# A change to a kernel

A Trainium2 kernel in raw Bass for eight cores. Each change is traced through the code before it is run; then its result is given, and at the end why.

## The inputs

From the reference program:

~~~python
D_MODEL = 2048
BATCH = 8
SEQ = 2048
DEPTH = 2
GATE_WIDTH = D_MODEL
SB_WIDTH = D_MODEL // 2
SB_HEAD_DIM = 128
SB_HEADS = SB_WIDTH // SB_HEAD_DIM
SB_BLOCK = 128
POOL_WIDTH = D_MODEL - SB_WIDTH
POOL_WINDOWS = (2, 4, 8, 16)
POOL_GROUPS = len(POOL_WINDOWS)
POOL_GROUP_DIM = POOL_WIDTH // POOL_GROUPS
EVEN_IN = 3 * SB_WIDTH + POOL_WIDTH + GATE_WIDTH
SCONV_WIDTH = D_MODEL // 2
SCONV_K = 3
CONF_WIDTH = D_MODEL - SCONV_WIDTH
CONF_K = 31
ODD_IN = 3 * SCONV_WIDTH + 2 * CONF_WIDTH + GATE_WIDTH
N_EVEN = (DEPTH + 1) // 2
N_ODD = DEPTH // 2
EPS = 1e-6
kernel_name = "hybrid_stickbreak_pool_shortconv_conformer"
def setup_inputs(seed: int = 0) -> dict:
    key = jax.random.key(seed)
    ks = jax.random.split(key, 20)
    f32 = jnp.float32
    nrm = lambda k, shape, s: jax.random.normal(k, shape, f32) * s
    return {
        "x": jax.random.normal(ks[0], (BATCH, SEQ, D_MODEL), f32),
        "ln_pre_even": 1.0 + nrm(ks[1], (N_EVEN, D_MODEL), 0.05),
        "w_in_even": nrm(ks[2], (N_EVEN, D_MODEL, EVEN_IN), D_MODEL ** -0.5),
        "pool_w": nrm(ks[3], (N_EVEN, POOL_GROUPS, POOL_GROUP_DIM, POOL_GROUP_DIM), POOL_GROUP_DIM ** -0.5),
        "pool_scale": 1.0 + nrm(ks[4], (N_EVEN, POOL_WIDTH), 0.1),
        "w_out_even": nrm(ks[5], (N_EVEN, D_MODEL, D_MODEL), D_MODEL ** -0.5),
        "ln_post_even": 1.0 + nrm(ks[6], (N_EVEN, D_MODEL), 0.05),
        "ln_pre_odd": 1.0 + nrm(ks[7], (N_ODD, D_MODEL), 0.05),
        "w_in_odd": nrm(ks[8], (N_ODD, D_MODEL, ODD_IN), D_MODEL ** -0.5),
        "sconv_w": nrm(ks[9], (N_ODD, SCONV_K, SCONV_WIDTH), SCONV_K ** -0.5),
        "dconv_w": nrm(ks[10], (N_ODD, CONF_K, CONF_WIDTH), CONF_K ** -0.5),
        "dconv_b": nrm(ks[11], (N_ODD, CONF_WIDTH), 0.02),
        "cnorm_g": 1.0 + nrm(ks[12], (N_ODD, CONF_WIDTH), 0.05),
        "cnorm_b": nrm(ks[13], (N_ODD, CONF_WIDTH), 0.02),
        "w_out_odd": nrm(ks[14], (N_ODD, D_MODEL, D_MODEL), D_MODEL ** -0.5),
        "ln_post_odd": 1.0 + nrm(ks[15], (N_ODD, D_MODEL), 0.05),
    }
~~~

## The kernel

This version passes the check below. Parts that the changes do not touch are left out, as marked.

~~~python
import numpy as np
from contextlib import ExitStack
import concourse.bass as bass
import concourse.mybir as mybir
from concourse.bass_utils import run_bass_kernel_spmd
F32 = mybir.dt.float32
BF16 = mybir.dt.bfloat16
F32R = mybir.dt.float32r
AF = mybir.ActivationFunctionType
ALU = mybir.AluOpType
S = 2048
D = 2048
EPS = 1e-6
QSCALE = float(1.0 / np.sqrt(128.0))
POOL_WINDOWS = (2, 4, 8, 16)
NEG = -1.0e30
class Tok:
    __slots__ = ("sem", "sid", "val")
    def __init__(self, sem, sid, val):
        self.sem, self.sid, self.val = sem, sid, val
class Chan:
    __slots__ = ("sem", "sid", "cnt")
    def __init__(self, sem, sid):
        self.sem, self.sid, self.cnt = sem, sid, 0
class Buf:
    __slots__ = ("w", "r", "old", "kids")
    def __init__(self, old=()):
        self.w = None
        self.r = {}
        self.old = list(old)
        self.kids = []
    def sub(self):
        b = Buf([self])
        self.kids.append(b)
        return b
class Eng:
    def __init__(self, h, sem, sid):
        self.h, self.sem, self.sid = h, sem, sid
        self.n = 0
        self.seen = {}
    def wait(self, tok):
        if tok is None:
            return
        if self.seen.get(tok.sid, 0) >= tok.val:
            return
        self.seen[tok.sid] = tok.val
        self.h.wait_ge(tok.sem, tok.val)
class K:
# ... lines 49 to 55 left out
        self.sp = self._eng("sp", nc.sync)
# ... lines 57 to 59 left out
    def new_sem(self, name):
        sem = self.st.enter_context(self.nc.semaphore(name))
        self._sid += 1
        return sem, self._sid
    def _eng(self, name, h):
        sem, sid = self.new_sem("s_" + name)
        return Eng(h, sem, sid)
    def chan(self):
        return Chan(*self.new_sem("d%d" % (self._sid + 1)))
    def place(self, name, shape, dt, off, nbytes):
        t = self.nc.alloc_sbuf_tensor_at(name, shape, dt, offset=off)
        lo, hi = off, off + nbytes
        b = Buf([o for l, h, o in self.places if l < hi and lo < h])
        self.places.append((lo, hi, b))
        return t, b
    def _old(self, eng, b):
        for o in b.old:
            if o.w is None and o.old:
                self._old(eng, o)
            for x in [o] + o.kids:
                eng.wait(x.w)
                for t in x.r.values():
                    eng.wait(t)
    def _deps(self, eng, reads, writes):
        for b in reads:
            eng.wait(b.w)
        for b in writes:
            if b.w is None:
                self._old(eng, b)
            eng.wait(b.w)
            for t in b.r.values():
                eng.wait(t)
    def _reg(self, tok, reads, writes):
        for b in reads:
            b.r[tok.sid] = tok
        for b in writes:
            b.w = tok
            b.r = {}
    def op(self, eng, fns, reads=(), writes=()):
        self._deps(eng, reads, writes)
        if not isinstance(fns, (list, tuple)):
            fns = [fns]
        ins = None
        for fn in fns:
            ins = fn()
        eng.n += 1
        ins.then_inc(eng.sem, 1)
        tok = Tok(eng.sem, eng.sid, eng.n)
        self._reg(tok, reads, writes)
        return tok
    def dma(self, eng, pairs, chan, reads=(), writes=()):
        self._deps(eng, reads, writes)
        if chan.cnt:
            eng.wait(Tok(chan.sem, chan.sid, chan.cnt))
        for out, in_ in pairs:
            chan.cnt += 16
            eng.h.dma_start(out=out, in_=in_).then_inc(chan.sem, 16)
        tok = Tok(chan.sem, chan.sid, chan.cnt)
        self.dma_last[chan.sid] = tok
        self._reg(tok, reads, writes)
        return tok
    def fence(self):
        toks = [Tok(e.sem, e.sid, e.n) for e in self.engs if e.n > 0] + list(self.dma_last.values())
        for e in self.engs:
            for t in toks:
                e.wait(t)
def build(layers=(0, 1)):
    nc = bass.Bass("TRN2", target_bir_lowering=False)
    def din(name, shape, dt=F32):
        return nc.dram_tensor(name, shape, dt, kind="ExternalInput").ap()
    x_in = din("x", [S, D])
    out_d = nc.dram_tensor("out", [S, D], F32, kind="ExternalOutput").ap()
    x1_d = nc.dram_tensor("x1s", [S, D], F32, kind="Internal").ap()
# ... lines 133 to 137 left out
    w1c = din("w1c", [8, 16, 128, 256])
    w1g = din("w1g", [8, 16, 128, 128])
    w1s = din("w1s", [8, 16, 128, 512])
    w1o = din("w1o", [4, 16, 128, 512])
# ... lines 142 to 145 left out
    with ExitStack() as st:
        k = K(nc, st)
        pe, act, dve, pool, sp = k.pe, k.act, k.dve, k.pool, k.sp
        T, A, V, G = nc.tensor, nc.scalar, nc.vector, nc.gpsimd
        MUL, ADD, SUB = ALU.mult, ALU.add, ALU.subtract
        BASE = 16512
        pos = {"c": BASE}
        def const(name, cols, dt, size):
            t = nc.alloc_sbuf_tensor_at(name, [128, cols], dt, offset=pos["c"])
            pos["c"] += (cols * size + 31) // 32 * 32
            return t
# ... lines 157 to 160 left out
        bones = const("bones", 128, F32, 4)
# ... lines 162 to 165 left out
        AB = R1o + 65536
        assert AB + 79200 <= 229344, AB
        cb_, fmb, epsb = Buf(), Buf(), Buf()
        R0 = nc.alloc_sbuf_tensor_at("R0", [128, 16, 2048], BF16, offset=R0o)
        R1 = nc.alloc_sbuf_tensor_at("R1", [128, 16, 2048], BF16, offset=R1o)
        Rc = nc.alloc_sbuf_tensor_at("Rc", [128, 32, 512], F32, offset=R0o)
        Ry = nc.alloc_sbuf_tensor_at("Ry", [128, 16, 2048], BF16, offset=R0o)
        banks = [st.enter_context(nc.psum_tensor("ps%d" % i, [128, 512], F32))[:, :] for i in range(8)]
        bankb = [Buf() for _ in range(8)]
        uid = {"n": 0}
        def place(name, shape, dt, off):
            size = 2 if dt == BF16 else 4
            n = size
            for s_ in shape[1:]:
                n *= s_
            uid["n"] += 1
            assert off + n <= 79200, (name, off + n)
            return k.place("%s_%d" % (name, uid["n"]), shape, dt, AB + off, n)
        psc = fm[:, 0:8]
        def swv(c, kk):
            return fm[:, 8 + c * 3 + kk: 9 + c * 3 + kk]
        def dbv(g):
            return fm[:, 32 + g:33 + g]
        def cgv(g):
            return fm[:, 64 + g:65 + g]
        def cbv(g):
            return fm[:, 96 + g:97 + g]
        invc = fm[:, 128:192]
        chs = k.chan()
        cst, cstb = place("cst", [128, 416], F32, 77024)
        k.dma(sp, [(cst[:], cst_d)], chs, writes=[cstb])
        k.dma(sp, [(fm[:], fm_d)], k.chan(), writes=[fmb])
        k.op(dve, lambda: V.tensor_copy(out=identb[:], in_=cst[:, 0:128]), reads=[cstb], writes=[cb_])
        k.op(dve, lambda: V.tensor_copy(out=negm[:], in_=cst[:, 128:256]), reads=[cstb], writes=[cb_])
        k.op(dve, lambda: V.tensor_copy(out=bones[:].bitcast(F32R), in_=cst[:, 256:384]), reads=[cstb], writes=[cb_])
        k.op(dve, lambda: V.tensor_copy(out=id32[:], in_=cst[:, 384:416]), reads=[cstb], writes=[cb_])
        k.op(dve, lambda: V.memset(epsc[:], EPS), writes=[epsb])
        onesR = bones[:].bitcast(F32R)
        nb = {"n": 0}
        def next_bank(lo, hi):
            b = lo + nb["n"] % (hi - lo)
            nb["n"] += 1
            return b
        def wview(src):
            return src.rearrange("dc p c -> p dc c")
        def proj(b, w, wb, c0, rhs, rb, lo, n=512):
            fns = [lambda dc=dc: T.matmul(banks[b][:, 0:n], lhsT=w[:, dc, c0:c0 + 128], rhs=rhs[:, dc, lo:lo + n],
                                          start=(dc == 0), stop=(dc == 15)) for dc in range(16)]
            k.op(pe, fns, reads=[wb] + rb, writes=[bankb[b]])
        def rstd_of(ss, dst, b):
            k.op(act, lambda: A.activation(out=dst, in_=ss, func=AF.Sqrt, scale=1.0 / D, bias=epsc[:, 0:1]),
                 reads=[b, epsb], writes=[b])
            k.op(dve, lambda: V.reciprocal(out=dst, in_=dst), reads=[b], writes=[b])
        def tr_evac(xn, xnb, dst, i, dstb, b0, b1):
            for hf, (bk, eng) in enumerate(((b0, act), (b1, dve))):
                pv = banks[bk].bitcast(BF16)
# ... lines 222 to 233 left out
        h1b = [[Buf(), Buf()] for _ in range(16)]
        def tgb(hb, tg):
            return [x for i in range(tg * 4, tg * 4 + 4) for x in hb[i]]
        yb = [[Buf() for _ in range(4)] for _ in range(16)]
        def y0(c, lo, hi):
            return R1[:, c, lo:hi]
        wgs = [place("wg", [128, 16, 512], BF16, 16384 * j) for j in range(2)]
# ... lines 241 to 245 left out
        gch = k.chan()
        def gate_load(b, t, tb, ch, pieces=1, after=None):
            if pieces == 1:
                k.dma(pool, [(t[:, :, 0:512], wview(w0g[b]))], ch, writes=[tb])
        def gate_unit(b, t, tb, cc, tg, bk):
            c = b * 4 + cc
            proj(bk, t, tb, cc * 128, R0, tgb(h0b, tg), tg * 512)
            k.op(act, lambda: A.activation(out=y0(c, tg * 512, (tg + 1) * 512), in_=banks[bk], func=AF.Silu),
                 reads=[bankb[bk]], writes=[yb[c][tg]])
# ... lines 255 to 257 left out
        def st_load(n):
            i = 15 - n
            t, tb = xt[n % 3]
            k.dma(sp, [(t[:], x_in[i * 128:(i + 1) * 128, :])], xc[n % 3], writes=[tb])
            if n == 0:
                k.dma(sp, [(gpre[:], gb_d[0])], gch, writes=[gpreb])
# ... lines 264 to 276 left out
        for p_ in range(4):
            pool.wait(xt[min(p_, 2)][1].w)
            k.dma(pool, [(wg0[:, p_ * 4:p_ * 4 + 4, :], w0g[0][p_ * 4:p_ * 4 + 4].rearrange("dc p c -> p dc c"))],
                  wpc[p_], writes=[wpb[p_]])
# ... lines 281 to 311 left out
        def wh_load(h):
            k.dma(pool, [(wh[h % 2][0][:], wview(w0h[h]))], whc[h % 2], writes=[wh[h % 2][1]])
# ... lines 314 to 337 left out
        def pj_bank():
            b = 6 + pj["n"] % 2
            pj["n"] += 1
            return b
        def pe_raw(fns, reads, writes):
            k._deps(pe, reads, writes)
            for fn in fns:
                fn()
        def head_units(h):
            P = h % 2
# ... lines 348 to 425 left out
        def s_t(s):
            n, bt = s["n"], 3 + s["id"] % 2
            a, ab = At[s["id"] % 4]
            at, atb = ATt[s["id"] % 4]
            fns = [lambda q=q: T.matmul(banks[bt][:, q * 128:(q + 1) * 128], lhsT=a[:, q * 128:(q + 1) * 128],
                                        rhs=identb[:], start=True, stop=True) for q in range(n // 128)]
            k.op(pe, fns, reads=[ab, cb_], writes=[bankb[bt]])
            k.op(act, lambda: A.activation(out=at[:, 0:n], in_=banks[bt][:, 0:n], func=AF.Copy),
                 reads=[bankb[bt]], writes=[atb])
# ... lines 435 to 458 left out
                    def g3_unit(cc, tg):
                        gate_unit(3, g3["t"], g3["b"], cc, tg, pj_bank())
# ... lines 461 to 490 left out
        U = [[place("U", [128, 528], F32, 2112 * (2 * c + j)) for j in range(2)] for c in range(4)]
# ... lines 492 to 496 left out
        wob = [None] * 4
# ... lines 498 to 544 left out
        for pas in range(2):
# ... lines 546 to 551 left out
            for tg in (3, 2, 1, 0):
                for gi in (2 * pas, 2 * pas + 1):
# ... lines 554 to 558 left out
                    if len(pend) > 1:
                        pool_lin(*pend.pop(0))
                if pas == 1 and tg > 0:
                    b = 4 - tg
                    wob[b] = [Buf(tgb(h0b, tg))]
                    k.dma(pool, [(R0[:, :, tg * 512:(tg + 1) * 512], wview(w0o[b]))], woch[b], writes=wob[b])
        pool_lin(*pend.pop(0))
        def wo0(dg, fc):
            if dg == 0:
                return blk0[fc // 8][0][:, fc % 8, :]
            tg = 4 - dg
            return R0[:, fc, tg * 512:(tg + 1) * 512]
        def out_phase(xin, xinb, ysrc, ybufs, wo, wob, gp, gpb, xrs, xrc, tmps, nbk, dst_d, dstb, stc, nxt=None):
            pend_n = []
            for n in range(16):
                i = 15 - n
                tg = i // 4
                xr, xrb = xrs[n % len(xrs)]
                k.dma(sp, [(xr[:], xin[i * 128:(i + 1) * 128, :])], xrc[n % len(xrs)],
                      reads=([xinb[i]] if xinb is not None else []), writes=[xrb])
                sb4 = Buf()
                s4 = stat[:, 32 + 4 * (n % 4):36 + 4 * (n % 4)]
                bks = []
                for dg in range(4):
                    bk = next_bank(0, nbk)
                    bks.append(bk)
                    fns = [lambda fc=fc: T.matmul(banks[bk], lhsT=ysrc(fc, i * 128, (i + 1) * 128), rhs=wo(dg, fc),
                                                  start=(fc == 0), stop=(fc == 15)) for fc in range(16)]
                    k.op(pe, fns, reads=ybufs(tg) + wob[dg], writes=[bankb[bk]])
                    tmp, tmpb = tmps[dg % 2]
                    k.op(act, lambda: A.activation(out=tmp[:], in_=banks[bk], func=AF.Square,
                                                   accum_out=s4[:, dg:dg + 1]),
                         reads=[bankb[bk], stc[n % 4]], writes=[tmpb, sb4])
                    if nxt is not None and dg == 1 and len(pend_n) > 1:
                        pend_n.pop(0)()
                rs = stat[:, 64 + 2 * (n % 4):65 + 2 * (n % 4)]
                k.op(dve, lambda: V.tensor_reduce(out=rs, in_=s4, axis=mybir.AxisListType.X, op=ADD),
                     reads=[sb4, stc[n % 4]], writes=[sb4])
                rstd_of(rs, rs, sb4)
                for dg in range(4):
                    bk = bks[dg]
                    tmp, tmpb = tmps[dg % 2]
                    sl = slice(dg * 512, (dg + 1) * 512)
                    k.op(dve, lambda: V.scalar_tensor_tensor(out=tmp[:], in0=banks[bk], scalar=rs, in1=gp[:, sl],
                                                             op0=MUL, op1=MUL),
                         reads=[bankb[bk], sb4, gpb], writes=[tmpb])
                    k.op(pool, lambda: G.tensor_tensor(out=xr[:, sl], in0=xr[:, sl], in1=tmp[:], op=ADD),
                         reads=[xrb, tmpb], writes=[xrb])
                stc[n % 4] = sb4
                k.dma(sp, [(dst_d[i * 128:(i + 1) * 128, :], xr[:])], xrc[n % len(xrs)], reads=[xrb],
                      writes=([dstb[i]] if dstb is not None else []))
                if nxt is not None:
                    pend_n.append(nxt(n, i, xr, xrb))
            for f in pend_n:
                f()
        stc = [Buf() for _ in range(4)]
        x1b = [Buf() for _ in range(16)]
        gpre1, gpre1b = place("gpre", [128, 2048], F32, 36928)
        k.dma(sp, [(gpre1[:], gb_d[2])], gch, writes=[gpre1b])
        xrs = [place("xr", [128, 2048], F32, 8192 * j) for j in range(2)]
        xn1 = [place("xn", [128, 2048], BF16, 16384 + 4096 * j) for j in range(2)]
        tmps = [place("tmp", [128, 512], F32, 73792 + 2048 * j) for j in range(2)]
        w1cs = [place("w1c", [128, 16, 256], BF16, 45120), None]
        w1cc = [k.chan(), k.chan()]
        k.dma(pool, [(w1cs[0][0][:], wview(w1c[0]))], w1cc[0], writes=[w1cs[0][1]])
        for i in range(16):
            for hf in range(2):
                h1b[i][hf] = Buf([yb[c][i // 4] for c in range(16)])
        def next_norm(n, i, xr, xrb):
            xnt, xnb = xn1[n % 2]
            b = Buf()
# ... lines 630 to 632 left out
            rstd_of(ss, rs, b)
            k.op(dve, lambda: V.scalar_tensor_tensor(out=xnt[:], in0=xr[:], scalar=rs, in1=gpre1[:], op0=MUL, op1=MUL),
                 reads=[xrb, b, gpre1b], writes=[xnb])
            return lambda: tr_evac(xnt, xnb, R1, i, h1b, 6, 7)
        if layers == (0,):
            out_phase(x_in, None, y0, lambda tg: [yb[c][tg] for c in range(16)], wo0, wob, gpost, gpostb, xrs,
                      [k.chan(), k.chan()], tmps, 6, out_d, None, stc)
            k.fence()
            return nc
        out_phase(x_in, None, y0, lambda tg: [yb[c][tg] for c in range(16)], wo0, wob, gpost, gpostb, xrs,
                  [k.chan(), k.chan()], tmps, 6, x1_d, x1b, stc, nxt=next_norm)
        allwo = [b for l in wob for b in l]
        Rcb = [Buf(allwo) for _ in range(32)]
        w1cs[1] = place("w1c", [128, 16, 256], BF16, 57408)
        Zt = [[place("Z", [128, 520], F32, 2080 * (4 * j + g)) for g in range(4)] for j in range(2)]
        wt, wtb = place("wt", [128, 1152], F32, 25856)
        Wd = [place("Wd", [128, 1152], F32, o) for o in (16640, 21248, 38656)]
        dt_, dtb = place("dt", [128, 4, 512], F32, 65600)
        sig = [place("sig", [128, 512], F32, 73792 + 2048 * j) for j in range(2)]
        cps = [place("cp", [128, 512], F32, 30464 + 2048 * j) for j in range(2)]
        sqs = [place("sq", [128, 512], F32, 34560 + 2048 * j) for j in range(2)]
        zch = [k.chan(), k.chan()]
        dbuf = [dtb.sub() for _ in range(4)]
        def w1c_load(c):
            k.dma(pool, [(w1cs[c % 2][0][:], wview(w1c[c]))], w1cc[c % 2], writes=[w1cs[c % 2][1]])
        w1c_load(1)
        k.dma(sp, [(wt[:], wt_d)], k.chan(), writes=[wtb])
        for j in range(2):
            for g in range(4):
                k.op(dve, lambda: V.memset(Zt[j][g][0][:, 512:520], 0.0), writes=[Zt[j][g][1]])
        ab = {"n": 0}
        def stage_a(c):
            w, wb = w1cs[c % 2]
            for tg in (3, 2, 1, 0):
                b1, b2 = ab["n"] % 4, (ab["n"] + 1) % 4
                ab["n"] += 2
                sg, sgb = sig[tg % 2]
                proj(b1, w, wb, 128, R1, tgb(h1b, tg), tg * 512)
                k.op(act, lambda: A.activation(out=sg[:], in_=banks[b1], func=AF.Sigmoid), reads=[bankb[b1]],
                     writes=[sgb])
                proj(b2, w, wb, 0, R1, tgb(h1b, tg), tg * 512)
                k.op(dve, lambda: V.tensor_tensor(
                    out=dt_[:, :, tg * 128:(tg + 1) * 128].bitcast(F32R),
                    in0=banks[b2].rearrange("p (u j) -> p j u", j=4),
                    in1=sg[:].rearrange("p (u j) -> p j u", j=4), op=MUL),
                    reads=[bankb[b2], sgb], writes=[dbuf[tg]])
            if c + 2 < 8:
                w1c_load(c + 2)
            pairs, zb = [], []
            for g in range(4):
                z, b = Zt[c % 2][g]
                zb.append(b)
                for j in range(4):
                    pairs.append((z[32 * j:32 * j + 32, 0:512], dt_[32 * g:32 * g + 32, j, :]))
            k.dma(sp, pairs, zch[c % 2], reads=dbuf, writes=zb)
        def build_w(gg):
            w, wb = Wd[gg % 3]
            k.op(dve, lambda: V.tensor_tensor(
                out=w[:].rearrange("p (a c) -> p a c", c=32).bitcast(F32R),
                in0=id32[:].unsqueeze(1).broadcast_to([128, 36, 32]),
                in1=wt[:, gg * 36:gg * 36 + 36].unsqueeze(2).broadcast_to([128, 36, 32]), op=MUL),
                reads=[cb_, wtb], writes=[wb])
        def stage_conv(c):
            for g in range(4):
                gg = 4 * c + g
                w, wb = Wd[gg % 3]
                z, zb = Zt[c % 2][g]
                bk = 4 + gg % 2
                build_w(gg)
                fns = [lambda du=du: T.matmul(banks[bk], lhsT=w[:, du * 128:(du + 1) * 128].bitcast(F32R),
                                              rhs=z[:, du:du + 512].bitcast(F32R), start=(du == 0), stop=(du == 8))
                       for du in range(9)]
                k.op(pe, fns, reads=[wb, zb], writes=[bankb[bk]])
                k.op(act, lambda: A.activation(out=Rc[:, gg, :], in_=banks[bk], func=AF.Identity, bias=dbv(gg)),
                     reads=[bankb[bk], fmb], writes=[Rcb[gg]])
                cp, cpb = cps[gg % 2]
                sq, sqb = sqs[gg % 2]
                k.op(dve, lambda: V.tensor_copy(out=cp[:].bitcast(F32R), in_=Rc[:, gg, :]), reads=[Rcb[gg]],
                     writes=[cpb])
                k.op(act, lambda: A.activation(out=sq[:].bitcast(F32R), in_=Rc[:, gg, :], func=AF.Square),
                     reads=[Rcb[gg]], writes=[sqb])
                if stq:
                    stq.pop(0)()
                stq.append(lambda gg=gg, cp=cp, cpb=cpb, sq=sq, sqb=sqb: stats(gg, cp, cpb, sq, sqb))
        stq = []
        def stats(gg, cp, cpb, sq, sqb):
            k.op(pe, lambda: T.matmul(banks[6], lhsT=onesR, rhs=cp[:].bitcast(F32R), start=(gg == 0),
                                      stop=(gg == 31)), reads=[cb_, cpb], writes=[bankb[6]])
            k.op(pe, lambda: T.matmul(banks[7], lhsT=onesR, rhs=sq[:].bitcast(F32R), start=(gg == 0),
                                      stop=(gg == 31)), reads=[cb_, sqb], writes=[bankb[7]])
        for c in range(8):
            stage_a(c)
            if c > 0:
                stage_conv(c - 1)
        wgo = (45120, 49216, 53312)
        wg1 = [place("wg1", [128, 16, 128], BF16, o) for o in wgo]
        wg1c = [k.chan() for _ in range(3)]
        def wg1_load(c):
            k.dma(pool, [(wg1[c % 3][0][:], wview(w1g[c]))], wg1c[c % 3], writes=[wg1[c % 3][1]])
        for c in range(3):
            wg1_load(c)
        gs = [place("gs", [128, 2048], F32, o) for o in (57408, 65600, 32800)]
        gsb = [[gs[j][1].sub() for _ in range(4)] for j in range(3)]
        def gate1(c, lo, hi):
            for tg in (3, 2, 1, 0):
                bk = next_bank(lo, hi)
                proj(bk, wg1[c % 3][0], wg1[c % 3][1], 0, R1, tgb(h1b, tg), tg * 512)
                k.op(act, lambda: A.activation(out=gs[c % 3][0][:, tg * 512:(tg + 1) * 512], in_=banks[bk],
                                               func=AF.Silu), reads=[bankb[bk]], writes=[gsb[c % 3][tg]])
            if c + 3 < 8:
                wg1_load(c + 3)
        gate1(0, 0, 4)
        stage_conv(7)
        stq.pop(0)()
        mean, meanb = place("mean", [128, 512], F32, 73792)
        rstd, rstdb = place("rstd", [128, 512], F32, 75840)
        k.op(act, lambda: A.activation(out=mean[:], in_=banks[6], func=AF.Copy), reads=[bankb[6]], writes=[meanb])
        k.op(dve, lambda: V.tensor_tensor(out=rstd[:], in0=mean[:], in1=mean[:], op=MUL), reads=[meanb],
             writes=[rstdb])
        k.op(dve, lambda: V.scalar_tensor_tensor(out=rstd[:], in0=banks[7], scalar=EPS, in1=rstd[:], op0=ADD,
                                                 op1=SUB), reads=[bankb[7], rstdb], writes=[rstdb])
        k.op(act, lambda: A.activation(out=rstd[:], in_=rstd[:], func=AF.Sqrt), reads=[rstdb], writes=[rstdb])
        k.op(dve, lambda: V.reciprocal(out=rstd[:], in_=rstd[:]), reads=[rstdb], writes=[rstdb])
        yp = [place("yp", [128, 4, 512], F32, o) for o in (16416, 24608)]
        ypc = [k.chan(), k.chan()]
        w1ss = [place("w1s", [128, 16, 512], BF16, 0), None]
        w1sc = [k.chan(), k.chan()]
        k.dma(pool, [(w1ss[0][0][:], wview(w1s[0]))], w1sc[0], writes=[w1ss[0][1]])
        yab = [Buf() for _ in range(8)]
        ybb = [[Buf() for _ in range(4)] for _ in range(8)]
        def ln_chunk(c):
            for g in range(4):
                gg = 4 * c + g
                r = Rc[:, gg, :]
                k.op(dve, lambda: V.tensor_tensor(out=r, in0=r, in1=mean[:], op=SUB), reads=[meanb, Rcb[gg]],
                     writes=[Rcb[gg]])
                k.op(dve, lambda: V.tensor_tensor(out=r, in0=r, in1=rstd[:], op=MUL), reads=[rstdb, Rcb[gg]],
                     writes=[Rcb[gg]])
                k.op(act, lambda: A.activation(out=r, in_=r, func=AF.Silu, scale=cgv(gg), bias=cbv(gg)),
                     reads=[Rcb[gg], fmb], writes=[Rcb[gg]])
            y, ypb = yp[c % 2]
            pairs = [(y[32 * g:32 * g + 32, r, :], Rc[32 * r:32 * r + 32, 4 * c + g, :])
                     for g in range(4) for r in range(4)]
            k.dma(sp, pairs, ypc[c % 2], reads=[Rcb[4 * c + g] for g in range(4)], writes=[ypb])
            o = Ry[:, 2 * c, :].rearrange("p (u r) -> p u r", r=4)
            g_ = gs[c % 3][0][:].rearrange("p (u r) -> p u r", r=4)
            yab[c].old = [Rcb[4 * c + g] for g in range(4)]
            for tg in range(4):
                ybb[c][tg].old = [Rcb[4 * c + g] for g in range(4)]
            k.op(dve, lambda: V.tensor_tensor(out=o, in0=y[:].rearrange("p r u -> p u r"), in1=g_, op=MUL),
                 reads=[ypb] + gsb[c % 3], writes=[yab[c]])
        ln_chunk(0)
        for c in range(1, 8):
            gate1(c, 0, 6)
            ln_chunk(c)
        w1ss[1] = place("w1s", [128, 16, 512], BF16, 16416)
        def w1s_load(c):
            k.dma(pool, [(w1ss[c % 2][0][:], wview(w1s[c]))], w1sc[c % 2], writes=[w1ss[c % 2][1]])
        w1s_load(1)
        Tt, Ttb_ = place("Tt", [128, 2056], F32, 32800)
        Ttb = [Ttb_.sub() for _ in range(5)]
        acc = [place("acc", [128, 512], F32, 41024 + 2048 * j) for j in range(2)]
        bcs = [place("bcs", [128, 512], F32, 45120 + 2048 * j) for j in range(2)]
        hct = [place("hct", [128, 512], F32, 49216 + 2048 * j) for j in range(2)]
        sgt = [place("sgt", [128, 512], F32, 53312 + 2048 * j) for j in range(2)]
        k.op(dve, lambda: V.memset(Tt[:, 2048:2056], 0.0), writes=[Ttb[4]])
        w1ob = [None] * 4
        w1oc = [k.chan() for _ in range(4)]
        w1ot = [None] * 4
        un = {"n": 0}
        for c in range(8):
            w, wb = w1ss[c % 2]
            if c == 6:
                w1ot[0] = place("wo1", [128, 16, 512], BF16, 57408)
                w1ob[0] = [w1ot[0][1]]
                k.dma(pool, [(w1ot[0][0][:], wview(w1o[0]))], w1oc[0], writes=w1ob[0])
            if c == 7:
                w1ot[1] = place("wo1", [128, 16, 512], BF16, 0)
                w1ob[1] = [w1ot[1][1]]
                k.dma(pool, [(w1ot[1][0][:], wview(w1o[1]))], w1oc[1], writes=w1ob[1])
            for tg in (3, 2, 1, 0):
                p_ = un["n"] % 2
                un["n"] += 1
                lo = tg * 512
                rb = tgb(h1b, tg)
                (sg, sgb), (bc, bcb), (hh, hhb), (ac, acb) = sgt[p_], bcs[p_], hct[p_], acc[p_]
                bk = next_bank(0, 8)
                proj(bk, w, wb, 384, R1, rb, lo)
# ... lines 821 to 823 left out
                proj(bk2, w, wb, 128, R1, rb, lo)
                k.op(dve, lambda: V.tensor_tensor(out=bc[:], in0=banks[bk2], in1=sg[:], op=MUL),
                     reads=[bankb[bk2], sgb], writes=[bcb])
                bk3 = next_bank(0, 8)
                proj(bk3, w, wb, 0, R1, rb, lo)
                k.op(act, lambda: A.activation(out=hh[:], in_=banks[bk3], func=AF.Copy), reads=[bankb[bk3]],
                     writes=[hhb])
                bk4 = next_bank(0, 8)
                proj(bk4, w, wb, 256, R1, rb, lo)
                k.op(dve, lambda: V.tensor_tensor(out=Tt[:, lo:lo + 512], in0=banks[bk4], in1=hh[:], op=MUL),
                     reads=[bankb[bk4], hhb], writes=[Ttb[tg]])
                k.op(dve, lambda: V.tensor_scalar(out=ac[:], in0=Tt[:, lo:lo + 512], scalar1=swv(c, 2), scalar2=None,
                                                  op0=MUL), reads=[Ttb[tg], fmb], writes=[acb])
                for sh, kk in ((1, 1), (2, 0)):
                    k.op(dve, lambda: V.scalar_tensor_tensor(out=ac[:], in0=Tt[:, lo + sh:lo + sh + 512],
                                                             scalar=swv(c, kk), in1=ac[:], op0=MUL, op1=ADD),
                         reads=[Ttb[tg], Ttb[tg + 1], fmb, acb], writes=[acb])
                k.op(dve, lambda: V.tensor_tensor(out=Ry[:, 2 * c + 1, lo:lo + 512], in0=ac[:], in1=bc[:], op=MUL),
                     reads=[acb, bcb], writes=[ybb[c][tg]])
                if c == 7 and tg >= 2:
                    b = 5 - tg
                    w1ob[b] = [Buf(tgb(h1b, tg))]
                    k.dma(pool, [(R1[:, :, lo:lo + 512], wview(w1o[b]))], w1oc[b], writes=w1ob[b])
            if c + 2 < 8:
                w1s_load(c + 2)
        def wo1(dg, fc):
            if dg < 2:
                return w1ot[dg][0][:, fc, :]
            tg = 5 - dg
            return R1[:, fc, tg * 512:(tg + 1) * 512]
        order1 = [c for c in range(8, 16)] + list(range(8))
        def y1(fi, lo, hi):
            fc = order1[fi]
            c16 = 2 * fc + 1 if fc < 8 else 2 * (fc - 8)
            return Ry[:, c16, lo:hi]
        gp1, gp1b = place("gpost", [128, 2048], F32, 16416)
        k.dma(sp, [(gp1[:], gb_d[3])], gch, writes=[gp1b])
        xr1 = [place("xr", [128, 2048], F32, 24608 + 8192 * j) for j in range(3)]
        tmp1 = [place("tmp", [128, 512], F32, 49184 + 2048 * j) for j in range(2)]
        out_phase(x1_d, x1b, y1, lambda tg: yab + [ybb[c][tg] for c in range(8)], lambda dg, fi: wo1(dg, order1[fi]),
                  w1ob, gp1, gp1b, xr1, [k.chan() for _ in range(3)], tmp1, 8, out_d, None, stc)
        k.fence()
    return nc
def _tile(w):
    return np.ascontiguousarray(w.reshape(16, 128, w.shape[1]))
def prep_weights(ln_pre_even, w_in_even, pool_w, pool_scale, w_out_even, ln_post_even,
# ... lines 870 to 874 left out
    wo1 = np.asarray(w_out_odd, f)[0]
# ... lines 876 to 883 left out
    m["w1c"] = np.stack([_tile(np.concatenate([W1[:, 3072 + c * 128:3072 + (c + 1) * 128],
                                               W1[:, 4096 + c * 128:4096 + (c + 1) * 128]], axis=1)) for c in range(8)])
    m["w1g"] = np.stack([_tile(W1[:, 5120 + (8 + c) * 128:5120 + (9 + c) * 128]) for c in range(8)])
    m["w1s"] = np.stack([_tile(np.concatenate([W1[:, c * 128:(c + 1) * 128], W1[:, 1024 + c * 128:1024 + (c + 1) * 128],
                                               W1[:, 2048 + c * 128:2048 + (c + 1) * 128],
                                               W1[:, 5120 + c * 128:5120 + (c + 1) * 128]], axis=1)) for c in range(8)])
    m["w1o"] = np.stack([_tile(wo1[:, b * 512:(b + 1) * 512]) for b in range(4)])
    gvs = [ln_pre_even, ln_post_even, ln_pre_odd, ln_post_odd]
    m["gb"] = np.stack([np.ascontiguousarray(np.broadcast_to(np.asarray(g, f)[0][None, :], (128, 2048))) for g in gvs])
    def rc(v):
        return np.tile(np.asarray(v, f)[0].reshape(32, 32).T, (4, 1))
# ... lines 895 to 905 left out
    wt = np.zeros((4, 32, 32, 9, 4), f)
    for du in range(9):
# ... lines 908 to 913 left out
    cst = np.zeros((128, 416), f)
# ... lines 915 to 935 left out
~~~

## The check

Each version is built for the chip and then run in the instruction-level simulator with its race detector on. The run must end, and the outputs must be finite and agree with the reference within bounds. A version can fail by a data race, a semaphore race, a deadlock, NaN or inf, wrong values, a read of memory that it has not written, or a refusal by the build. The simulator fills memory that was never written with NaN and refuses most reads of bytes that still belong to an earlier tile.

## Change 1, to the kernel above

~~~diff
--- before.py
+++ after.py
@@ -197,10 +197,9 @@
         k.dma(sp, [(fm[:], fm_d)], k.chan(), writes=[fmb])
         k.op(dve, lambda: V.tensor_copy(out=identb[:], in_=cst[:, 0:128]), reads=[cstb], writes=[cb_])
         k.op(dve, lambda: V.tensor_copy(out=negm[:], in_=cst[:, 128:256]), reads=[cstb], writes=[cb_])
-        k.op(dve, lambda: V.tensor_copy(out=bones[:].bitcast(F32R), in_=cst[:, 256:384]), reads=[cstb], writes=[cb_])
+        k.op(dve, lambda: V.tensor_copy(out=bones[:], in_=cst[:, 256:384]), reads=[cstb], writes=[cb_])
         k.op(dve, lambda: V.tensor_copy(out=id32[:], in_=cst[:, 384:416]), reads=[cstb], writes=[cb_])
         k.op(dve, lambda: V.memset(epsc[:], EPS), writes=[epsb])
-        onesR = bones[:].bitcast(F32R)
         nb = {"n": 0}
         def next_bank(lo, hi):
             b = lo + nb["n"] % (hi - lo)
@@ -568,7 +567,7 @@
                 return blk0[fc // 8][0][:, fc % 8, :]
             tg = 4 - dg
             return R0[:, fc, tg * 512:(tg + 1) * 512]
-        def out_phase(xin, xinb, ysrc, ybufs, wo, wob, gp, gpb, xrs, xrc, tmps, nbk, dst_d, dstb, stc, nxt=None):
+        def out_phase(xin, xinb, ysrc, ybufs, wo, wob, gp, gpb, xrs, xrc, tmps, nbk, dst_d, dstb, stc, nxt=None, tail=()):
             pend_n = []
             for n in range(16):
                 i = 15 - n
@@ -609,7 +608,12 @@
                       writes=([dstb[i]] if dstb is not None else []))
                 if nxt is not None:
                     pend_n.append(nxt(n, i, xr, xrb))
-            for f in pend_n:
+            tail = list(tail)
+            for f in pend_n[:-1]:
+                f()
+            for f in tail[:2]:
+                f()
+            for f in pend_n[-1:] + tail[2:]:
                 f()
         stc = [Buf() for _ in range(4)]
         x1b = [Buf() for _ in range(16)]
@@ -639,91 +643,91 @@
                       [k.chan(), k.chan()], tmps, 6, out_d, None, stc)
             k.fence()
             return nc
+        sig = [place("sig", [128, 512], F32, 53312 + 2048 * j) for j in range(2)]
+        dt_, dtb = place("dt", [128, 4, 512], F32, 28736)
+        dbuf = [dtb.sub() for _ in range(4)]
+        ab = {"n": 0}
+        def w1c_load(c):
+            k.dma(pool, [(w1cs[c % 2][0][:], wview(w1c[c]))], w1cc[c % 2], writes=[w1cs[c % 2][1]])
+        def glu(c, tg):
+            w, wb = w1cs[c % 2]
+            b1, b2 = ((4, 5), (0, 1), (2, 3))[ab["n"] % 3]
+            ab["n"] += 1
+            sg, sgb = sig[tg % 2]
+            proj(b1, w, wb, 128, R1, tgb(h1b, tg), tg * 512)
+            k.op(act, lambda: A.activation(out=sg[:], in_=banks[b1], func=AF.Sigmoid), reads=[bankb[b1]],
+                 writes=[sgb])
+            proj(b2, w, wb, 0, R1, tgb(h1b, tg), tg * 512)
+            k.op(dve, lambda: V.tensor_tensor(
+                out=dt_[:, :, tg * 128:(tg + 1) * 128].bitcast(F32R),
+                in0=banks[b2].rearrange("p (u j) -> p j u", j=4),
+                in1=sg[:].rearrange("p (u j) -> p j u", j=4), op=MUL),
+                reads=[bankb[b2], sgb], writes=[dbuf[tg]])
         out_phase(x_in, None, y0, lambda tg: [yb[c][tg] for c in range(16)], wo0, wob, gpost, gpostb, xrs,
-                  [k.chan(), k.chan()], tmps, 6, x1_d, x1b, stc, nxt=next_norm)
+                  [k.chan(), k.chan()], tmps, 6, x1_d, x1b, stc, nxt=next_norm,
+                  tail=[lambda tg=tg: glu(0, tg) for tg in (3, 2, 1, 0)])
         allwo = [b for l in wob for b in l]
         Rcb = [Buf(allwo) for _ in range(32)]
         w1cs[1] = place("w1c", [128, 16, 256], BF16, 57408)
         Zt = [[place("Z", [128, 520], F32, 2080 * (4 * j + g)) for g in range(4)] for j in range(2)]
-        wt, wtb = place("wt", [128, 1152], F32, 25856)
-        Wd = [place("Wd", [128, 1152], F32, o) for o in (16640, 21248, 38656)]
-        dt_, dtb = place("dt", [128, 4, 512], F32, 65600)
-        sig = [place("sig", [128, 512], F32, 73792 + 2048 * j) for j in range(2)]
-        cps = [place("cp", [128, 512], F32, 30464 + 2048 * j) for j in range(2)]
-        sqs = [place("sq", [128, 512], F32, 34560 + 2048 * j) for j in range(2)]
-        zch = [k.chan(), k.chan()]
-        dbuf = [dtb.sub() for _ in range(4)]
-        def w1c_load(c):
-            k.dma(pool, [(w1cs[c % 2][0][:], wview(w1c[c]))], w1cc[c % 2], writes=[w1cs[c % 2][1]])
+        wt, wtb = place("wt", [128, 1152], F32, 36928)
+        Wd = [place("Wd", [128, 1152], F32, o) for o in (16640, 21248, 65600)]
+        sqs = [place("sq", [128, 512], F32, 70208 + 2048 * j) for j in range(2)]
+        acs, acsb = place("acs", [128, 512], F32, 74304)
+        acq, acqb = place("acq", [128, 512], F32, 76352)
+        zch = [[k.chan() for _ in range(4)] for _ in range(2)]
         w1c_load(1)
         k.dma(sp, [(wt[:], wt_d)], k.chan(), writes=[wtb])
         for j in range(2):
             for g in range(4):
-                k.op(dve, lambda: V.memset(Zt[j][g][0][:, 512:520], 0.0), writes=[Zt[j][g][1]])
-        ab = {"n": 0}
-        def stage_a(c):
-            w, wb = w1cs[c % 2]
-            for tg in (3, 2, 1, 0):
-                b1, b2 = ab["n"] % 4, (ab["n"] + 1) % 4
-                ab["n"] += 2
-                sg, sgb = sig[tg % 2]
-                proj(b1, w, wb, 128, R1, tgb(h1b, tg), tg * 512)
-                k.op(act, lambda: A.activation(out=sg[:], in_=banks[b1], func=AF.Sigmoid), reads=[bankb[b1]],
-                     writes=[sgb])
-                proj(b2, w, wb, 0, R1, tgb(h1b, tg), tg * 512)
-                k.op(dve, lambda: V.tensor_tensor(
-                    out=dt_[:, :, tg * 128:(tg + 1) * 128].bitcast(F32R),
-                    in0=banks[b2].rearrange("p (u j) -> p j u", j=4),
-                    in1=sg[:].rearrange("p (u j) -> p j u", j=4), op=MUL),
-                    reads=[bankb[b2], sgb], writes=[dbuf[tg]])
-            if c + 2 < 8:
-                w1c_load(c + 2)
-            pairs, zb = [], []
+                k.op(pool, lambda: G.memset(Zt[j][g][0][:, 512:520], 0.0), writes=[Zt[j][g][1]])
+        k.op(pool, lambda: G.memset(acs[:], 0.0), writes=[acsb])
+        k.op(pool, lambda: G.memset(acq[:], 0.0), writes=[acqb])
+        def z_load(c):
             for g in range(4):
                 z, b = Zt[c % 2][g]
-                zb.append(b)
-                for j in range(4):
-                    pairs.append((z[32 * j:32 * j + 32, 0:512], dt_[32 * g:32 * g + 32, j, :]))
-            k.dma(sp, pairs, zch[c % 2], reads=dbuf, writes=zb)
+                k.dma(sp, [(z[32 * j:32 * j + 32, 0:512], dt_[32 * g:32 * g + 32, j, :]) for j in range(4)],
+                      zch[c % 2][g], reads=dbuf, writes=[b])
         def build_w(gg):
+            if gg >= 32:
+                return
             w, wb = Wd[gg % 3]
             k.op(dve, lambda: V.tensor_tensor(
                 out=w[:].rearrange("p (a c) -> p a c", c=32).bitcast(F32R),
                 in0=id32[:].unsqueeze(1).broadcast_to([128, 36, 32]),
                 in1=wt[:, gg * 36:gg * 36 + 36].unsqueeze(2).broadcast_to([128, 36, 32]), op=MUL),
                 reads=[cb_, wtb], writes=[wb])
-        def stage_conv(c):
-            for g in range(4):
-                gg = 4 * c + g
-                w, wb = Wd[gg % 3]
-                z, zb = Zt[c % 2][g]
-                bk = 4 + gg % 2
-                build_w(gg)
-                fns = [lambda du=du: T.matmul(banks[bk], lhsT=w[:, du * 128:(du + 1) * 128].bitcast(F32R),
-                                              rhs=z[:, du:du + 512].bitcast(F32R), start=(du == 0), stop=(du == 8))
-                       for du in range(9)]
-                k.op(pe, fns, reads=[wb, zb], writes=[bankb[bk]])
-                k.op(act, lambda: A.activation(out=Rc[:, gg, :], in_=banks[bk], func=AF.Identity, bias=dbv(gg)),
-                     reads=[bankb[bk], fmb], writes=[Rcb[gg]])
-                cp, cpb = cps[gg % 2]
-                sq, sqb = sqs[gg % 2]
-                k.op(dve, lambda: V.tensor_copy(out=cp[:].bitcast(F32R), in_=Rc[:, gg, :]), reads=[Rcb[gg]],
-                     writes=[cpb])
-                k.op(act, lambda: A.activation(out=sq[:].bitcast(F32R), in_=Rc[:, gg, :], func=AF.Square),
-                     reads=[Rcb[gg]], writes=[sqb])
-                if stq:
-                    stq.pop(0)()
-                stq.append(lambda gg=gg, cp=cp, cpb=cpb, sq=sq, sqb=sqb: stats(gg, cp, cpb, sq, sqb))
-        stq = []
-        def stats(gg, cp, cpb, sq, sqb):
-            k.op(pe, lambda: T.matmul(banks[6], lhsT=onesR, rhs=cp[:].bitcast(F32R), start=(gg == 0),
-                                      stop=(gg == 31)), reads=[cb_, cpb], writes=[bankb[6]])
-            k.op(pe, lambda: T.matmul(banks[7], lhsT=onesR, rhs=sq[:].bitcast(F32R), start=(gg == 0),
-                                      stop=(gg == 31)), reads=[cb_, sqb], writes=[bankb[7]])
-        for c in range(8):
-            stage_a(c)
-            if c > 0:
-                stage_conv(c - 1)
+        def conv(gg):
+            c, g = divmod(gg, 4)
+            w, wb = Wd[gg % 3]
+            z, zb = Zt[c % 2][g]
+            bk = 6 + gg % 2
+            fns = [lambda du=du: T.matmul(banks[bk], lhsT=w[:, du * 128:(du + 1) * 128].bitcast(F32R),
+                                          rhs=z[:, du:du + 512].bitcast(F32R), start=(du == 0), stop=(du == 8))
+                   for du in range(9)]
+            k.op(pe, fns, reads=[wb, zb], writes=[bankb[bk]])
+            build_w(gg + 3)
+            k.op(act, lambda: A.activation(out=Rc[:, gg, :], in_=banks[bk], func=AF.Identity, bias=dbv(gg)),
+                 reads=[bankb[bk], fmb], writes=[Rcb[gg]])
+            sq, sqb = sqs[gg % 2]
+            k.op(act, lambda: A.activation(out=sq[:], in_=Rc[:, gg, :], func=AF.Square),
+                 reads=[Rcb[gg]], writes=[sqb])
+            k.op(pool, lambda: G.tensor_tensor(out=acs[:], in0=acs[:], in1=Rc[:, gg, :], op=ADD),
+                 reads=[Rcb[gg], acsb], writes=[acsb])
+            k.op(pool, lambda: G.tensor_tensor(out=acq[:], in0=acq[:], in1=sq[:], op=ADD),
+                 reads=[sqb, acqb], writes=[acqb])
+        for gg in range(3):
+            build_w(gg)
+        z_load(0)
+        w1c_load(2)
+        for c in range(1, 8):
+            for n_, tg in enumerate((3, 2, 1, 0)):
+                glu(c, tg)
+                if c < 7:
+                    conv(4 * (c - 1) + n_)
+            z_load(c)
+            if c + 2 < 8:
+                w1c_load(c + 2)
         wgo = (45120, 49216, 53312)
         wg1 = [place("wg1", [128, 16, 128], BF16, o) for o in wgo]
         wg1c = [k.chan() for _ in range(3)]
@@ -731,36 +735,39 @@
             k.dma(pool, [(wg1[c % 3][0][:], wview(w1g[c]))], wg1c[c % 3], writes=[wg1[c % 3][1]])
         for c in range(3):
             wg1_load(c)
-        gs = [place("gs", [128, 2048], F32, o) for o in (57408, 65600, 32800)]
+        for g in range(4):
+            conv(24 + g)
+        gs = [place("gs", [128, 2048], F32, o) for o in (57408, 28736, 65600)]
         gsb = [[gs[j][1].sub() for _ in range(4)] for j in range(3)]
-        def gate1(c, lo, hi):
+        def gate1(c):
             for tg in (3, 2, 1, 0):
-                bk = next_bank(lo, hi)
+                bk = next_bank(0, 6)
                 proj(bk, wg1[c % 3][0], wg1[c % 3][1], 0, R1, tgb(h1b, tg), tg * 512)
                 k.op(act, lambda: A.activation(out=gs[c % 3][0][:, tg * 512:(tg + 1) * 512], in_=banks[bk],
                                                func=AF.Silu), reads=[bankb[bk]], writes=[gsb[c % 3][tg]])
             if c + 3 < 8:
                 wg1_load(c + 3)
-        gate1(0, 0, 4)
-        stage_conv(7)
-        stq.pop(0)()
-        mean, meanb = place("mean", [128, 512], F32, 73792)
-        rstd, rstdb = place("rstd", [128, 512], F32, 75840)
-        k.op(act, lambda: A.activation(out=mean[:], in_=banks[6], func=AF.Copy), reads=[bankb[6]], writes=[meanb])
-        k.op(dve, lambda: V.tensor_tensor(out=rstd[:], in0=mean[:], in1=mean[:], op=MUL), reads=[meanb],
-             writes=[rstdb])
-        k.op(dve, lambda: V.scalar_tensor_tensor(out=rstd[:], in0=banks[7], scalar=EPS, in1=rstd[:], op0=ADD,
-                                                 op1=SUB), reads=[bankb[7], rstdb], writes=[rstdb])
-        k.op(act, lambda: A.activation(out=rstd[:], in_=rstd[:], func=AF.Sqrt), reads=[rstdb], writes=[rstdb])
-        k.op(dve, lambda: V.reciprocal(out=rstd[:], in_=rstd[:]), reads=[rstdb], writes=[rstdb])
-        yp = [place("yp", [128, 4, 512], F32, o) for o in (16416, 24608)]
-        ypc = [k.chan(), k.chan()]
-        w1ss = [place("w1s", [128, 16, 512], BF16, 0), None]
+        yp = [place("yp", [128, 4, 512], F32, o) for o in (16384, 36928)]
+        ypc = [[k.chan() for _ in range(4)] for _ in range(2)]
+        mean, meanb = place("mean", [128, 512], F32, 24576)
+        rstd, rstdb = place("rstd", [128, 512], F32, 26624)
+        ypb = [[yp[j][1].sub() for _ in range(4)] for j in range(2)]
         w1sc = [k.chan(), k.chan()]
-        k.dma(pool, [(w1ss[0][0][:], wview(w1s[0]))], w1sc[0], writes=[w1ss[0][1]])
+        def ln_prep():
+            for bk, a_, b_ in ((6, acs, acsb), (7, acq, acqb)):
+                k.op(pe, lambda: T.matmul(banks[bk], lhsT=bones[:], rhs=a_[:], start=True, stop=True),
+                     reads=[cb_, b_], writes=[bankb[bk]])
+            k.op(act, lambda: A.activation(out=mean[:], in_=banks[6], func=AF.Copy), reads=[bankb[6]],
+                 writes=[meanb])
+            k.op(dve, lambda: V.tensor_tensor(out=rstd[:], in0=mean[:], in1=mean[:], op=MUL), reads=[meanb],
+                 writes=[rstdb])
+            k.op(dve, lambda: V.scalar_tensor_tensor(out=rstd[:], in0=banks[7], scalar=EPS, in1=rstd[:], op0=ADD,
+                                                     op1=SUB), reads=[bankb[7], rstdb], writes=[rstdb])
+            k.op(act, lambda: A.activation(out=rstd[:], in_=rstd[:], func=AF.Sqrt), reads=[rstdb], writes=[rstdb])
+            k.op(dve, lambda: V.reciprocal(out=rstd[:], in_=rstd[:]), reads=[rstdb], writes=[rstdb])
         yab = [Buf() for _ in range(8)]
         ybb = [[Buf() for _ in range(4)] for _ in range(8)]
-        def ln_chunk(c):
+        def ln_a(c):
             for g in range(4):
                 gg = 4 * c + g
                 r = Rc[:, gg, :]
@@ -768,30 +775,52 @@
                      writes=[Rcb[gg]])
                 k.op(dve, lambda: V.tensor_tensor(out=r, in0=r, in1=rstd[:], op=MUL), reads=[rstdb, Rcb[gg]],
                      writes=[Rcb[gg]])
+        def ln_b(c):
+            for g in range(4):
+                gg = 4 * c + g
+                r = Rc[:, gg, :]
                 k.op(act, lambda: A.activation(out=r, in_=r, func=AF.Silu, scale=cgv(gg), bias=cbv(gg)),
                      reads=[Rcb[gg], fmb], writes=[Rcb[gg]])
-            y, ypb = yp[c % 2]
-            pairs = [(y[32 * g:32 * g + 32, r, :], Rc[32 * r:32 * r + 32, 4 * c + g, :])
-                     for g in range(4) for r in range(4)]
-            k.dma(sp, pairs, ypc[c % 2], reads=[Rcb[4 * c + g] for g in range(4)], writes=[ypb])
+                y = yp[c % 2][0]
+                k.dma(sp, [(y[32 * g:32 * g + 32, r_, :], Rc[32 * r_:32 * r_ + 32, gg, :]) for r_ in range(4)],
+                      ypc[c % 2][g], reads=[Rcb[gg]], writes=[ypb[c % 2][g]])
+        def ln_c(c):
+            y = yp[c % 2][0]
             o = Ry[:, 2 * c, :].rearrange("p (u r) -> p u r", r=4)
             g_ = gs[c % 3][0][:].rearrange("p (u r) -> p u r", r=4)
             yab[c].old = [Rcb[4 * c + g] for g in range(4)]
             for tg in range(4):
                 ybb[c][tg].old = [Rcb[4 * c + g] for g in range(4)]
             k.op(dve, lambda: V.tensor_tensor(out=o, in0=y[:].rearrange("p r u -> p u r"), in1=g_, op=MUL),
-                 reads=[ypb] + gsb[c % 3], writes=[yab[c]])
-        ln_chunk(0)
-        for c in range(1, 8):
-            gate1(c, 0, 6)
-            ln_chunk(c)
+                 reads=ypb[c % 2] + gsb[c % 3], writes=[yab[c]])
+        gate1(0)
+        for g in range(4):
+            conv(28 + g)
+        w1ss = [place("w1s", [128, 16, 512], BF16, 0), None]
+        k.dma(pool, [(w1ss[0][0][:], wview(w1s[0]))], w1sc[0], writes=[w1ss[0][1]])
+        gate1(1)
+        ln_prep()
+        ln_a(0)
+        ln_b(0)
+        gate1(2)
+        ln_a(1)
+        ln_c(0)
+        for c in range(3, 8):
+            ln_b(c - 2)
+            gate1(c)
+            ln_a(c - 1)
+            ln_c(c - 2)
+        ln_b(6)
+        ln_a(7)
+        ln_b(7)
+        ln_c(6)
         w1ss[1] = place("w1s", [128, 16, 512], BF16, 16416)
         def w1s_load(c):
             k.dma(pool, [(w1ss[c % 2][0][:], wview(w1s[c]))], w1sc[c % 2], writes=[w1ss[c % 2][1]])
         w1s_load(1)
-        Tt, Ttb_ = place("Tt", [128, 2056], F32, 32800)
+        Tt, Ttb_ = place("Tt", [128, 2056], F32, 65600)
         Ttb = [Ttb_.sub() for _ in range(5)]
-        acc = [place("acc", [128, 512], F32, 41024 + 2048 * j) for j in range(2)]
+        acc = [place("acc", [128, 512], F32, 74304 + 2048 * j) for j in range(2)]
         bcs = [place("bcs", [128, 512], F32, 45120 + 2048 * j) for j in range(2)]
         hct = [place("hct", [128, 512], F32, 49216 + 2048 * j) for j in range(2)]
         sgt = [place("sgt", [128, 512], F32, 53312 + 2048 * j) for j in range(2)]
@@ -803,9 +832,11 @@
         for c in range(8):
             w, wb = w1ss[c % 2]
             if c == 6:
-                w1ot[0] = place("wo1", [128, 16, 512], BF16, 57408)
-                w1ob[0] = [w1ot[0][1]]
-                k.dma(pool, [(w1ot[0][0][:], wview(w1o[0]))], w1oc[0], writes=w1ob[0])
+                w1ot[0] = [place("wo1", [128, 8, 512], BF16, o) for o in (32800, 57408)]
+                w1ob[0] = [w1ot[0][0][1], w1ot[0][1][1]]
+                for hf in range(2):
+                    k.dma(pool, [(w1ot[0][hf][0][:], wview(w1o[0][hf * 8:hf * 8 + 8]))], k.chan(),
+                          writes=[w1ob[0][hf]])
             if c == 7:
                 w1ot[1] = place("wo1", [128, 16, 512], BF16, 0)
                 w1ob[1] = [w1ot[1][1]]
@@ -832,6 +863,8 @@
                 proj(bk4, w, wb, 256, R1, rb, lo)
                 k.op(dve, lambda: V.tensor_tensor(out=Tt[:, lo:lo + 512], in0=banks[bk4], in1=hh[:], op=MUL),
                      reads=[bankb[bk4], hhb], writes=[Ttb[tg]])
+                if c == 0 and tg == 3:
+                    ln_c(7)
                 k.op(dve, lambda: V.tensor_scalar(out=ac[:], in0=Tt[:, lo:lo + 512], scalar1=swv(c, 2), scalar2=None,
                                                   op0=MUL), reads=[Ttb[tg], fmb], writes=[acb])
                 for sh, kk in ((1, 1), (2, 0)):
@@ -847,8 +880,10 @@
             if c + 2 < 8:
                 w1s_load(c + 2)
         def wo1(dg, fc):
-            if dg < 2:
-                return w1ot[dg][0][:, fc, :]
+            if dg == 0:
+                return w1ot[0][fc // 8][0][:, fc % 8, :]
+            if dg == 1:
+                return w1ot[1][0][:, fc, :]
             tg = 5 - dg
             return R1[:, fc, tg * 512:(tg + 1) * 512]
         order1 = [c for c in range(8, 16)] + list(range(8))
~~~

### Trace

1. Hunks in order.
   - `bones` is written as plain F32 and `onesR` goes.
   - `out_phase` gains `tail`, run between the last `pend_n` entries.
   - `sig` moves to 53312 and `dt_` to 28736. `glu` uses banks (4,5), (0,1), (2,3).
   - `wt` moves to 36928 and `Wd[2]` to 65600. `sqs` is at 70208, `acs` at 74304, `acq` at 76352. `zch` becomes 8 channels, and `conv` uses banks 6 and 7.
   - `gs` sits at 57408, 28736, 65600; `yp` at 16384, 36928; `mean` at 24576, `rstd` at 26624. `ln_chunk` splits into `ln_a`, `ln_b`, `ln_c`.
   - `Tt` moves to 65600 and `acc` to 74304.
   - `w1ot[0]` becomes two halves at 32800 and 57408; `ln_c(7)` moves inside the c=0, tg=3 unit; `wo1` follows.

2. Tail. At the end of `out_phase`, `pend_n` holds the last one or two norms (n=14, 15, so i=1, 0). `glu(0,3)` and `glu(0,2)` read `h1b` rows 12-15 and 8-11, whose norms were emitted long before. tg=1 and tg=0 follow i=0. Banks 0-5 go through `bankb`, and transposes use 6 and 7. `tail` lambdas bind `tg=tg`. Writes to `sig` and `dt_` wait through `old` on whatever was placed there, with readers as of emission. The placements of `blk0` and `gpost` are left out, so their exact overlap is not judged.

3. New operands. `T.matmul(banks[bk], lhsT=bones[:], rhs=a_[:], ...)` is fp32 on both sides, [128,128] by [128,512], one bank. The Pool adds use `acs`, `acq`, `Rc`, `sq`, all SBUF; the Trainium skill's PSUM page bars GpSimd from PSUM only. `acs` and `acq` are zeroed by `G.memset` first. Each read-modify-write lists its buffer in reads and writes, so Pool waits on its own semaphore between adds. `acq` ends at 76352+2048=78400, below 79200.

4. Conv pipeline. `build_w(0..2)` fill three slots, and `conv(gg)` is followed by `build_w(gg+3)`, which waits on the PE read. c=1: conv(0..3) on `Zt[0]`, then `z_load(1)` to `Zt[1]`. c=4: conv(12..15) on `Zt[1]`, then `z_load(4)` to `Zt[0]`. c=7: no conv, `z_load(7)` to `Zt[1]` behind conv(20..23); conv(24..27) then read `Zt[0]` and conv(28..31) read `Zt[1]`. `glu(c+1)` writes `dbuf` after the four `z_load(c)` tokens, each on its own channel sid, so none replaces another in `b.r`. Every wait names a token emitted earlier, so no cycle can form.

5. Could `mean` (24576-26624) hit `Wd[1]` (21248-25856) while conv(31) reads it? `ln_prep` is emitted after conv(28..31), and the first write goes through `_old`, which waits on `Wd[1]`'s readers. Likewise `yp[0]` against `Wd[0]`, and `gs[2]` against `Wd[2]` and `sqs`. These are ordered.

6. The LN schedule. `gate1(3)` writes `gs[0]` after `ln_c(0)`; `gate1(7)` writes `gs[1]` after `ln_c(4)`. `ln_b(7)` loads `yp[1]` after `ln_c(5)`. The slots hold. The last one, `ln_c(7)`, reads `yp[1]` (36928-45120) and `gs[7 % 3]`, which is `gs[1]` (28736-36928), and is emitted only in unit c=0, tg=3.

7. What is issued between `gate1(7)` and `ln_c(7)`? `w1ss[1] = place("w1s", [128, 16, 512], BF16, 16416)` covers 16416 to 16416+16384=32800. That overlaps `gs[1]` in bytes 28736-32800, 4064 bytes, columns 0 to 1015. `w1s_load(1)` is issued right there, before the c loop. Its `_old` walk waits on `gsb[1]` as registered then: writer ACT `gate1(7)`, reader `ln_c(4)`. It also waits on `ln_c(6)` through `yp[0]`. `ln_c(7)` has no token yet.

8. Does anything order the other side? `ln_c(7)` has `reads=ypb[c % 2] + gsb[c % 3]`, and its writes are `yab[7]`. It waits on the sp DMA, on ACT, and on the Rc buffers. `w1ss[1][1]` is not among them. The DVE op before it waits on projections with `w1ss[0]`, channel `w1sc[0]`, not `w1sc[1]`. So the DMA write of columns 0-1015 of `gs[1]` and the DVE read of them are unordered: a race on every schedule. In the old layout `gs[1]` was at 65600, out of reach of `w1ss[1]`, and `ln_chunk(7)` preceded the load.

9. The other moved tiles. `Tt` (65600-73824) covers `gs[2]` and `sqs[1]`, whose last readers are already emitted; `acc` covers `acs` and `acq`, read last by `ln_prep`.

10. `w1ot[0]` halves: 32800-40992 and 57408-65600, loaded at c=6 after `ln_c(7)`, so those loads are ordered. But `xr1` is unchanged at 24608 + 8192*j, so `xr1[1]` is 32800-40992, exactly the first half. In the final `out_phase`, n=1 loads `xr1[1]`, having waited only for the n=0 matmul that reads the half. The n=1, dg=0 matmul reads `w1ot[0][0]` again with `wob[0]`, whose writer is the old load; nothing waits on the new DMA. This is a second race, and from there the weights hold x1 data.

11. Weighing. Both faults are unordered DMA writes against engine accesses. The `gs[1]` one comes first in program order, during the first short-conv unit; the `xr1[1]` one follows in the last phase. Both would also spoil values, but the race detector should meet the conflict first. The forecast is a data race on `gs[1]` between `w1s_load(1)` and `ln_c(7)`.

Verdict before the run: it fails with a data race (chance of passing: 3 in 100).

### Result

The version failed with a data race.

~~~text
RaceCondition: Single-core race (core 0)
READ(gs_87_19318) without proper synchronization with prior op WRITE(w1s_94_20585) that updates d56 to 16, but this READ only waited on d56 >= 0. The prior op is SDMA packets on SWDGE queue 0 (qPoolDynamic) engines 0,1,2,3,4,5,6,7,8,9,10,11,12,13,14,15 (#42 on engine 0).
Prior Instruction I-20595 :  PL DMACopy out=[dt.bfloat16@w1s_94_20585_set:[[8192, 128], [512, 16], [1, 512]]] in=[dt.float32@w1s_set+1048576:[[512, 128], [65536, 16], [1, 512]]] queue=qPoolDynamic mode=Copy oob_is_err=True cce_op=AluOpType.bypass single_packet=False ant_dge_precooked=False  update:S[d56]+=16
Current Instruction I-20704 : DVE TensorTensor out=[dt.bfloat16@Ry_53_set+28672:[[32768, 128], [1, 2048]]] in=[dt.float32@yp_90_19321_set:[[2048, 128], [1, 512], [512, 4]], dt.float32@gs_87_19318_set:[[2048, 128], [1, 2048]]] op=AluOpType.mult  update:S[s_dve]++1
~~~

## Trying a fix

Steps 7 and 8 found it: `w1s_94` at offset 1048576 is `w1s_load(1)` raising d56; the DVE read of `gs_87` is `ln_c(7)`. The load must follow that read. Step 10's slip, `xr1[1]` over `w1ot[0][0]`, needs free bytes: 40992 and 65600 serve.

~~~diff
--- before.py
+++ after.py
@@ -818,5 +818,4 @@
         def w1s_load(c):
             k.dma(pool, [(w1ss[c % 2][0][:], wview(w1s[c]))], w1sc[c % 2], writes=[w1ss[c % 2][1]])
-        w1s_load(1)
         Tt, Ttb_ = place("Tt", [128, 2056], F32, 65600)
         Ttb = [Ttb_.sub() for _ in range(5)]
@@ -866,4 +865,5 @@
                 if c == 0 and tg == 3:
                     ln_c(7)
+                    w1s_load(1)
                 k.op(dve, lambda: V.tensor_scalar(out=ac[:], in0=Tt[:, lo:lo + 512], scalar1=swv(c, 2), scalar2=None,
                                                   op0=MUL), reads=[Ttb[tg], fmb], writes=[acb])
@@ -894,5 +894,5 @@
         gp1, gp1b = place("gpost", [128, 2048], F32, 16416)
         k.dma(sp, [(gp1[:], gb_d[3])], gch, writes=[gp1b])
-        xr1 = [place("xr", [128, 2048], F32, 24608 + 8192 * j) for j in range(3)]
+        xr1 = [place("xr", [128, 2048], F32, o) for o in (24608, 40992, 65600)]
         tmp1 = [place("tmp", [128, 512], F32, 49184 + 2048 * j) for j in range(2)]
         out_phase(x1_d, x1b, y1, lambda tg: yab + [ybb[c][tg] for c in range(8)], lambda dg, fi: wo1(dg, order1[fi]),
~~~

At its new place the load's `_old` walk finds the `ln_c(7)` token in `gsb[1]`, and c=1 still waits for the load. The `xr1` tiles now end at 32800, 49184 and 73792, clear of both `w1ot[0]` halves and of `tmp1` at 49184 to 53280. Their first writes wait for `Tt`, `bcs` and `hct`. No wait points backwards. What remains is a fault hidden after the first race, which the printed lines do not show. Chance of passing: 91 in 100.

The patched version passed the check.

The pass shows that the simulator's race detector found nothing unordered in this run; the patched version was not run on a chip. The patch cures the race: `w1s_load(1)` now waits for `ln_c(7)` in the first short-conv unit. The `xr1` hunk was not tested alone. The forecast's "`Tt`, `bcs` and `hct`" is wrong: `xr1[1]` ends at 49184 and `hct` starts at 49216.

## Why change 1 failed

The deciding rule is in the code: a wait can name only a token already registered, and `_old` runs when the load is emitted. Before the change, `gs[1]` at 65600 lay outside `w1ss[1]`, and `ln_chunk(7)` preceded the load. A chip would be harmed (not run): the Trainium skill's architecture overview calls unsynchronised access by independent engines a real hazard, so DVE may read weight bits as gates.

The trace in hindsight. The forecast was right. Steps 7 and 8 decided it: the 4064-byte overlap recounts.

Step 9 says `Tt` "covers `gs[2]` and `sqs[1]`"; `Tt` ends at 73824 and `sqs[1]` at 74304, so that cover is partial. Step 10's "having waited only for the n=0 matmul" is false: that load also waits on the half's own load, `x1b[14]` and older tiles there. Its "nothing waits on the new DMA" holds for the n=1 matmul, but not for every engine: the Pool add waits on `xrb`.

The second fault is real by the code: `xr1[1]` and the half both hold 32800 to 40992, and no n=1 PE wait names the load. No run shows it; the patched version lacks it, with `xr1` at 24608, 40992 and 65600. Step 7 names `ln_c(4)` as the reader still registered on `gsb[1]`; that is false, because `gate1(7)`, emitted after that read, reset `b.r`, so only the writer was left on `gsb[1]`. The race does not depend on it.

Step 1's "run between the last `pend_n` entries" holds only for `tail[:2]`; the other two units run after the last entry. Step 2 left `blk0` and `gpost` unjudged.

To carry over. When a tile's last read is moved past the load of a tile placed over it, check whether that read is registered before the load is emitted; here `_old` waits only on tokens already recorded, so recompute the byte ranges of every moved offset against later placements.
